# A change to a kernel

A Trainium2 kernel in raw Bass. Each change is traced through the code before it is run; then its result is given, and at the end why.

## The inputs

From the reference program:

~~~python
D_MODEL = 1024
BATCH = 1
SEQ = 1024
DEPTH = 2
DEC_BATCH = 8
DEC_SEQ = 8
PAST_LEN = 1024
PAGE_SIZE = 128
RWKV_HEAD = 64
RWKV_HEADS = D_MODEL // RWKV_HEAD
DECAY_LORA = 64
ICL_LORA = 64
GN_EPS = 64e-5
ATT_HEAD_DIM = 64
ATT_HEADS = D_MODEL // ATT_HEAD_DIM
ATT_KV_HEADS = 4
ATT_GROUP = ATT_HEADS // ATT_KV_HEADS
WINDOW = 128
BLOCK = WINDOW
ATT_SCALE = ATT_HEAD_DIM ** -0.5
NEG = -1e30
N_A = (DEPTH + 1) // 2
N_B = DEPTH // 2
ALPHA = (2 * DEPTH) ** 0.25
BETA = (8 * DEPTH) ** -0.25
LN_EPS = 1e-5
kernel_name = 'rwkv7_swa_sink_alibi_deepnorm_step'
_drawn_inputs = setup_inputs
def setup_inputs(seed: int = 0) -> dict:
    key = jax.random.key(seed)
    ks = jax.random.split(key, 26)
    f32 = jnp.float32
    D, H, N = D_MODEL, RWKV_HEADS, RWKV_HEAD
    HQ, HKV = ATT_HEADS * ATT_HEAD_DIM, ATT_KV_HEADS * ATT_HEAD_DIM
    wb = min(WINDOW, PAST_LEN)
    nrm = lambda k, shape, s: s * jax.random.normal(k, shape, f32)
    att_cols = jnp.concatenate([jnp.ones((HQ + HKV,), f32), jnp.full((HKV,), BETA, f32), jnp.ones((HQ,), f32)])
    return {
        'x_prompt': nrm(ks[0], (BATCH, SEQ, D), 1.0),
        'x_sample': nrm(ks[1], (DEC_BATCH, DEC_SEQ, D), 1.0),
        'state_wkv': nrm(ks[2], (N_A, DEC_BATCH, H, N, N), 0.3),
        'state_shift': nrm(ks[3], (N_A, DEC_BATCH, D), 1.0),
        'cache_win_k': nrm(ks[4], (N_B, DEC_BATCH, wb, ATT_KV_HEADS, ATT_HEAD_DIM), 1.0),
        'cache_win_v': nrm(ks[5], (N_B, DEC_BATCH, wb, ATT_KV_HEADS, ATT_HEAD_DIM), 1.0),
        'ln_g': 1.0 + nrm(ks[6], (DEPTH, D), 0.05),
        'ln_b': nrm(ks[7], (DEPTH, D), 0.02),
        'rwkv_mu': jax.random.uniform(ks[8], (N_A, 6, D), f32),
        'rwkv_w_in': nrm(ks[9], (N_A, 4, D, D), D ** -0.5) * jnp.array([1.0, 1.0, BETA, 1.0], f32)[None, :, None, None],
        'rwkv_w0': jax.random.uniform(ks[10], (N_A, D), f32, -6.0, 1.0),
        'rwkv_w1': nrm(ks[11], (N_A, D, DECAY_LORA), D ** -0.5),
        'rwkv_w2': nrm(ks[12], (N_A, DECAY_LORA, D), 0.5 * DECAY_LORA ** -0.5),
        'rwkv_a0': nrm(ks[13], (N_A, D), 0.3),
        'rwkv_a1': nrm(ks[14], (N_A, D, ICL_LORA), D ** -0.5),
        'rwkv_a2': nrm(ks[15], (N_A, ICL_LORA, D), 0.5 * ICL_LORA ** -0.5),
        'rwkv_k_k': 0.85 + nrm(ks[16], (N_A, D), 0.05),
        'rwkv_k_a': 1.0 + nrm(ks[17], (N_A, D), 0.05),
        'rwkv_r_k': nrm(ks[18], (N_A, H, N), 0.1),
        'rwkv_gn_g': 1.0 + nrm(ks[19], (N_A, D), 0.05),
        'rwkv_gn_b': nrm(ks[20], (N_A, D), 0.02),
        'rwkv_w_out': nrm(ks[21], (N_A, D, D), BETA * D ** -0.5),
        'att_w_in': nrm(ks[22], (N_B, D, 2 * HQ + 2 * HKV), D ** -0.5) * att_cols,
        'att_sinks': nrm(ks[23], (N_B, ATT_HEADS), 1.0),
        'att_w_out': nrm(ks[24], (N_B, HQ, D), BETA * HQ ** -0.5),
    }
def setup_inputs(seed=0):
    import zlib
    import numpy as np
    out = dict(_drawn_inputs(seed))
    spreads = {}
    factors = {'rwkv_r_k': 3.05, 'rwkv_gn_g': 6.909, 'rwkv_gn_b': 26.897, 'att_sinks': 63.059}
    for name, (base, spread) in spreads.items():
        noise = np.random.default_rng([zlib.crc32(name.encode()), seed]).standard_normal(out[name].shape)
        drawn = base * np.exp(spread * noise) if base else spread * noise
        out[name] = __import__('jax').numpy.asarray(drawn.astype(out[name].dtype))
    for name, factor in factors.items():
        out[name] = (out[name] * factor).astype(out[name].dtype)
    return out
~~~

## The kernel

This version passes the check below. Parts that the changes do not touch are left out, as marked.

~~~python
# ... lines 1 to 3 stand in the diff
from concourse import mybir
F32 = mybir.dt.float32
F32R = mybir.dt.float32r
ALU = mybir.AluOpType
ACT = mybir.ActivationFunctionType
AX = mybir.AxisListType.X
D = 1024
DT = D // 128
SEQ, NB, NT = 1024, 8, 8
N = SEQ + NB * NT
TILES = SEQ // 128
H, HD = 16, 64
C = 64
KVH, G = 4, 4
WIN = 128
# ... lines 19 to 26 left out
class Tensors:
    def __init__(self, nc, stage, group=None):
        self.nc, self.stage, self.stack, self.sems = nc, stage, ExitStack(), []
        self.group = group
    def __enter__(self):
        return self
    def __exit__(self, *e):
        if self.group is not None:
            self.group.sems += self.sems
        elif self.sems:
            self.nc.clear_and_free_semaphores(self.sems)
            self.nc.all_engine_barrier()
        self.stack.close()
    def sb(self, name, *shape, dtype=F32):
        return self.stack.enter_context(self.nc.sbuf_tensor(f"{self.stage}_{name}", list(shape), dtype))
    def ps(self, name, *shape):
        return self.stack.enter_context(self.nc.psum_tensor(f"{self.stage}_{name}", list(shape), F32))
    def sem(self, name):
        self.sems.append(self.nc.alloc_semaphore(f"{self.stage}_{name}"))
        return self.sems[-1]
def held(eng, sem, value, turns):
    eng.wait_ge(sem, value)
    eng.sem_inc(turns, 1)
def both(ap):
# ... lines 51 to 66 stand in the diff
        sigma, reset = m.sb("sigma", 128, N), m.sb("reset", 128, N)
        decay = m.sb("decay", 128, 2, 3, N)
        step_size = m.sb("step_size", 128, 2, N)
# ... lines 70 to 85 stand in the diff
        vec, bonused, dotted, dots_kept = (m.sem(x) for x in ("vec", "bonused", "dotted", "dots_kept"))
        r_loaded, early_stored, late_stored, reset_loaded, shift_copied = (m.sem(x) for x in (
            "r_loaded", "early_stored", "late_stored", "reset_loaded", "shift_copied"))
        V, R, K, G_ = range(4)
        JOBS = 4 * DT
        MIX = {"v": (0, 2), "g": (1, 3), "w": (2, 4), "r": (3, 0), "a": (4, 5), "k": (5, 1)}
        MIX_AT = {1: ("g", 0), 2: ("g", 4), 3: ("w", 0), 4: ("w", 4), 6: ("r", 0), 7: ("r", 4),
                  9: ("a", 0), 10: ("a", 4), 12: ("k", 0), 13: ("k", 4)}
        LORA_AT = {5: ("w", 0), 11: ("a", 1)}
        VEC = 8
# ... lines 96 to 101 stand in the diff
            return tile.rearrange("p (h k c) -> p h k c", h=2, k=2)
        with nc.Block() as block:
            @block.sync
            def _(sp):
                def load_weights(n):
                    if n >= 2:
                        sp.wait_ge(w_split, n - 1)
                    sp.dma_start(wt[:, n % 2], a["w_in"][n // DT][n % DT]).then_inc(w_loaded[n % 2], 16)
# ... lines 110 to 122 left out
                def load_r(j):
                    sp.wait_ge(r_stored[j % 2], 16 * (j // 2 + 1))
                    if j == 0:
                        sp.wait_ge(split, DT * 3)
                    else:
                        sp.wait_ge(vec, VEC * (j - 1) + 3)
                    sp.dma_start(r_in[:], scr["r"][j]).then_inc(r_loaded, 16)
                def store_early(j):
                    sp.wait_ge(vec, VEC * j + 4)
                    store_tiles(sp, scr["kr"][:, :, 1], j, outs[:, 1], early_stored)
                    store_tiles(sp, scr["bk"][:, :, 1], j, outs[:, 3], early_stored)
                def store_late(j):
                    sp.wait_ge(vec, VEC * j + 8)
# ... lines 136 to 149 stand in the diff
                load_lora2(1)
                sp.dma_start(outp["shift"], a["x_last"]).then_inc(shift_copied, 16)
                for n in range(JOBS):
                    j = n - K * DT
                    if n + 2 < JOBS:
                        load_weights(n + 2)
                    if n in MIX_AT and MIX_AT[n][0] == "g":
                        for d in range(MIX_AT[n][1], MIX_AT[n][1] + 4):
                            sp.wait_ge(mixed, mix_done("g", d))
                            sp.dma_start(scr["xg"][d], xs[:, d, :]).then_inc(mix_stored, 16)
                    if 2 <= n < DT + 2:
                        store_values(n - 2)
                    if DT < n <= 2 * DT:
                        sp.wait_ge(evacuated, 3 * n)
                        sp.dma_start(scr["r"][n - DT - 1], out[:, (n - 1) % 2]).then_inc(r_stored[(n - 1) % 2], 16)
                    if n == 2 * DT - 1:
                        sp.wait_ge(mixed, mix_done("k", DT - 1))
# ... lines 167 to 185 stand in the diff
                sp.wait_ge(early_stored, 64 * DT)
                sp.wait_ge(late_stored, 64 * DT)
                sp.wait_ge(shift_copied, 16)
            @block.gpsimd
            def _(pool):
                for j in range(DT):
                    pool.wait_ge(decayed, 3 * j + 1)
                    prompt, sample = both(decay[:, j % 2, 1])
# ... lines 194 to 196 left out
            def _(pe):
                def turn_values(n):
                    s = n % 2
                    if n == 0:
                        pe.wait_ge(small_loaded, SMALLS)
                    pe.wait_ge(evacuated, 3 * n + 3)
                    for k in range(2):
                        for t in range(4):
                            cols = slice(512 * k + 128 * t, 512 * k + 128 * t + 128)
                            mm = pe.transpose(acc[:, s, k, 128 * t:128 * t + 128], out[:, s, cols], ident[:])
                        mm.then_inc(v_turned, 1)
                    pe.transpose(acc[0:64, s, 2, 0:128], out[:, s, SEQ:N], ident[:]).then_inc(v_turned, 1)
                def lora1_step(name, l, d):
# ... lines 210 to 212 left out
                    for k in range(2):
                        for h in range(2):
                            cols = slice(HALF_N * h + HALF_K * k, HALF_N * h + HALF_K * k + HALF_K)
# ... lines 216 to 237 left out
                def dot_products(j):
                    pe.wait_ge(bonused, j + 1)
                    pe.wait_ge(lora_kept, 4 * min(j + 2, DT))
                    for t in range(TILES + 1):
                        n = min(128, N - 128 * t)
                        mm = pe.matmul(side[0:n, 0, HALF_K + 2 * t:HALF_K + 2 * t + 2], bonus[:, 128 * t:128 * t + n], headpick[:], start=True, stop=True)
                    mm.then_inc(dotted, 1)
                def step(n, d):
                    phase, i, s = n // DT, n % DT, n % 2
                    if d == 0:
                        pe.wait_ge(w_split, n + 1)
                        if n >= 2:
                            pe.wait_ge(evacuated, 3 * (n - 1))
                            if n - 2 < DT:
                                pe.wait_ge(v_kept, 3 * (n - 1))
                            elif K * DT <= n - 2 < G_ * DT:
                                pe.wait_ge(logged, 2 * (n - 1 - K * DT))
                    if i == 0:
                        pe.wait_ge(rounded, DT * phase + d + 1)
                    for q, (w, r) in enumerate(((w_high, high), (w_low, high), (w_high, low))):
                        if i == 0 and q == 2:
                            pe.wait_ge(split, DT * phase + d + 1)
                        for k, (n0, width) in enumerate(PARTS):
                            mm = pe.matmul(acc[:, s, k, 0:width], w[:, s, d, :], r[:, d, n0:n0 + width], start=d == 0 and q == 0, stop=d == DT - 1 and q == 2)
                            if d == DT - 1 and q == 2:
# ... lines 263 to 273 stand in the diff
                        if 0 <= j < DT and d < 4:
# ... lines 275 to 282 stand in the diff
                    q, place = MIX[name]
                    if name == "v":
                        act.wait_ge(x_loaded[d], 16)
                    elif name == "g":
                        act.wait_ge(split, d + 1)
                    elif name == "w":
                        act.wait_ge(mix_stored, 16 * DT)
                    elif name == "r":
                        act.wait_ge(hid_acc, 1)
                    elif name == "a":
                        act.wait_ge(split, DT + d + 1)
# ... lines 294 to 297 left out
                    prompt, sample = both(xs[:, d, :])
                    act.activation(prompt, xpad[:, d, 0:SEQ], ACT.Copy, scale=factor).then_inc(scaled, 1)
                    act.activation(sample, pad[:, :, 0:NT], ACT.Copy, scale=factor).then_inc(scaled, 1)
                def round_tokens(phase, d):
                    at = DT * phase + d
                    if phase:
                        if d < DT - 1:
                            act.wait_ge(freed, (DT - 1) * (phase - 1) + d + 1)
# ... lines 306 to 313 stand in the diff
                    act.activation(high[:, d, :], src, ACT.Copy).then_inc(rounded, 1)
                def round_weights(n):
                    act.wait_ge(w_loaded[n % 2], 16 * (n // 2 + 1))
                    if n >= 2:
                        act.wait_ge(acc_made, 3 * (n - 1))
                    act.activation(w_high[:, n % 2], wt[:, n % 2], ACT.Copy).then_inc(w_rounded, 1)
                def evacuate(n):
                    s, before = n % 2, n - 2
                    if 0 <= before < DT:
                        act.wait_ge(v_turned, 3 * (before + 1))
# ... lines 324 to 338 left out
                def keep_lora(j, p):
# ... lines 340 to 352 left out
                    dst = two((sigma[:], step_size[:, j % 2])[l])[:, :, k, :]
                    act.activation(dst, side[:, :, 0:HALF_K], ACT.Sigmoid, bias=(w0, a0)[l][:, j:j + 1]).then_inc(lora_kept, 1)
                def square_keys(j):
                    act.wait_ge(evacuated, 3 * (K * DT + j) + 3)
                    if j:
                        act.wait_ge(summed, 3 * j)
                    act.activation(square[:], out[:, j % 2], ACT.Square, scale=k_k[:, j:j + 1]).then_inc(squared, 1)
# ... lines 360 to 373 left out
                def decays(j):
                    now, before, inverse = (decay[:, j % 2, k] for k in range(3))
                    act.wait_ge(scanned, j + 1)
                    if j >= 2:
                        act.wait_ge(vec, VEC * (j - 1))
                    act.activation(before[:, 1:N], now[:, 0:N - 1], ACT.Exp, scale=DECAY).then_inc(decayed, 1)
# ... lines 380 to 386 left out
                round_weights(0)
                for d in range(1, DT):
# ... lines 389 to 401 stand in the diff
                        round_weights(n + 1)
                    if n - 1 in LORA_AT:
                        keep_hidden(LORA_AT[n - 1][1])
                    if n in MIX_AT:
                        for d in range(MIX_AT[n][1], MIX_AT[n][1] + 4):
                            scale(MIX_AT[n][0], d)
                    if n in (DT - 1, 2 * DT - 1):
                        for d in range(DT - 1):
                            round_tokens(n // DT + 1, d)
# ... lines 411 to 417 stand in the diff
                            keep_lora(j, 2)
# ... lines 419 to 425 left out
                            decays(j)
# ... lines 427 to 434 stand in the diff
                    q, place = MIX[name]
# ... lines 436 to 438 left out
                    o, x = both(xs[:, d, :]), (xpad[:, d, 1:1 + SEQ], pad[:, :, 1:1 + NT])
                    for k in range(2):
                        dve.wait_ge(scaled, 2 * (DT * q + d) + k + 1)
# ... lines 442 to 448 stand in the diff
                    dve.wait_ge(acc_made, 3 * (n - 1))
                    dve.tensor_copy(w_high[:, n % 2], wt[:, n % 2]).then_inc(w_copied, 1)
                def rest_of_weights(n):
                    first, last = K * DT + 1, G_ * DT + 1
                    if first <= n <= last:
                        dve.wait_ge(w_copied, n - first + 1)
                    else:
                        dve.wait_ge(w_rounded, n + 1 if n < first else n - last + first)
                    dve.tensor_tensor(w_low[:, n % 2], wt[:, n % 2], w_high[:, n % 2].bitcast(F32), ALU.subtract).then_inc(w_split, 1)
# ... lines 458 to 466 left out
                def keep_dots(j):
                    dve.wait_ge(dotted, j + 1)
                    src = side[:, 0, HALF_K:HALF_K + 2 * TILES + 2].rearrange("p (t h) -> p t h", h=2)
# ... lines 470 to 511 left out
                def decay_keys(j):
                    at = VEC * j
                    dve.wait_ge(ones_set, 2 * j + 2)
                    dve.wait_ge(vec, at + 6)
                    dve.tensor_tensor(kt, kt, decay[:, j % 2, 1], ALU.mult).then_inc(vec, 1)
                    dve.tensor_tensor(bh, bh, decay[:, j % 2, 2], ALU.mult).then_inc(vec, 1)
                dve.wait_ge(mu_loaded, 16)
                dve.tensor_scalar(rest_mu[:], mu[:], -1.0, 1.0, ALU.mult, ALU.add).then_inc(mu_made, 1)
# ... lines 520 to 523 left out
                rest_of_weights(0)
                for d in range(1, DT):
# ... lines 526 to 532 stand in the diff
                        rest_of_tokens(n // DT, DT - 1)
                    if n == G_ * DT:
                        for d in range(4, DT):
# ... lines 536 to 548 stand in the diff
                            rest_of_tokens(n // DT + 1, d)
# ... lines 550 to 563 stand in the diff
                            decay_keys(j - 1)
                    if n == G_ * DT - 1:
                        for d in range(4):
                            rest_of_tokens(G_, d)
                dve.wait_ge(dots_kept, DT)
                chunks = keep["bonus"][:, 0:2 * TILES, :].rearrange("p (t q) j -> p t q j", q=2)
                for q in range(2):
                    for h in range(2):
                        src = dots[64 * q:64 * q + 64, 0:TILES, :].rearrange("p t (j h) -> p t j h", h=2)[:, :, :, h]
                        dve.tensor_copy(chunks[64 * h:64 * h + 64, :, q, :], src).then_inc(dots_kept, 1)
                for h in range(2):
                    src = dots[0:64, TILES:TILES + 1, :].rearrange("p t (j h) -> p t j h", h=2)[:, :, :, h]
                    dve.tensor_copy(keep["bonus"][64 * h:64 * h + 64, 2 * TILES:2 * TILES + 1, :], src).then_inc(dots_kept, 1)
def store_tiles(eng, dram, j, row, stored):
    tiles = dram.shape[2]
# ... lines 579 to 591 stand in the diff
        state, state_end = m.sb("state", 128, 2, DT, 64), m.sb("state_end", 128, DT, 64)
        z, u = m.sb("z", 128, DT, 64), m.sb("u", 128, DT, 64)
        y2, y3 = (m.sb(x, 128, DT, 64) for x in ("y2", "y3"))
# ... lines 595 to 616 stand in the diff
        solving, solved_wide, below_made, inv_turned = (m.sem(x) for x in (
            "solving", "solved_wide", "below_made", "inv_turned"))
# ... lines 619 to 624 left out
        own_made, own_kept, own_scaled, own_ended, u_owned, v_owned, own_s, own_done = (m.sem(x) for x in (
            "own_made", "own_kept", "own_scaled", "own_ended", "u_owned", "v_owned", "own_s", "own_done"))
# ... lines 627 to 636 stand in the diff
            return c // 2, slice(64 * (c % 2), 64 * (c % 2) + 64)
        def over_heads(mask):
# ... lines 639 to 641 left out
        def inverse(c, k):
            return inv[:, c % 2, 512 * k:512 * k + 512].rearrange("p (j n) -> p j n", j=DT)
# ... lines 644 to 651 left out
        with nc.Block() as block:
            @block.sync
            def _(sp):
                def load_operands(c):
                    t, cols = place(c)
                    if c >= 2:
                        sp.wait_ge(rows_made, 2 * (c - 1))
                    sp.dma_start(bk[:, c % 2], scr["bk"][t, :, :, :, cols]).then_inc(bk_loaded[c % 2], 16)
                    if c >= 4:
                        sp.wait_ge(y_made, c - 3)
                    sp.dma_start(kr[:, c % 4], scr["kr"][t, :, :, :, cols]).then_inc(kr_loaded[c % 4], 16)
                def load_values(c):
                    if c >= 3:
                        sp.wait_ge(y_made, c - 2)
                        sp.wait_ge(bonus_made, 2 * (c - 2))
                    sp.dma_start(v_rows[:, c % 3], scr["vt"][c]).then_inc(v_loaded[c % 3], 16)
                def load_gate(c):
                    t, cols = place(c)
                    if c >= 2:
                        sp.wait_ge(y_gated, c - 1)
                    sp.dma_start(gate[:, c % 2], scr["g"][t, :, :, cols]).then_inc(gate_loaded[c % 2], 16)
                def store_gated(c):
# ... lines 674 to 684 stand in the diff
                    if live(i + 1):
                        load_values(i + 1)
                    if i == 1:
                        sp.dma_start(s_sample[:], a["s_sample"]).then_inc(s_loaded, 16)
                    if i == TILES:
                        ahead(sp)
# ... lines 691 to 1157 left out
HALF = D // 2
# ... lines 1159 to 1165 left out
        high, low = parts
        work, gain, shift, ident = lines["work"], lines["gain"], lines["shift"], lines["ident"]
        sums, less_mean, squares, root, scale = (m.sb(x, 128, ROW_TILES) for x in ("sums", "less_mean", "squares", "root", "scale"))
        eps = m.sb("eps", 128, 1)
# ... lines 1170 to 1174 left out
        w_high, w_low, r_high, r_low = (m.sem(x) for x in ("w_high", "w_low", "r_high", "r_low"))
        acc_made, added, summed, centred, squared, rooted, inverted, gained, normed = (m.sem(x) for x in (
            "acc_made", "added", "summed", "centred", "squared", "rooted", "inverted", "gained", "normed"))
# ... lines 1178 to 1273 left out
                def round_weights(half, tiles):
                    act.wait_ge(w_raw_loaded, 16 * (half + 1))
                    for d in tiles:
                        act.activation(w[half][0][:, d, :], w_raw[:, d, :], ACT.Copy).then_inc(w_high, 1)
# ... lines 1278 to 1326 left out
                def rest_of_weights(half, tiles):
                    for d in tiles:
                        dve.wait_ge(w_high, DT * half + d + 1)
                        dve.tensor_tensor(w[half][1][:, d, :], w_raw[:, d, :], w[half][0][:, d, :].bitcast(F32), ALU.subtract).then_inc(w_low, 1)
# ... lines 1331 to 1388 left out
def attention_projections(nc, group, a, scr, tables, parts, wt, weights, out, sample):
    m = Tensors(nc, "qkvg", group)
    r_high, r_low = parts
    w_high, w_low = weights
    w_loaded, stored = ([m.sem(f"{x}{i}") for i in range(2)] for x in ("loaded", "stored"))
    w_rounded, w_split, acc_made, evacuated, dve_turns = (m.sem(x) for x in ("w_rounded", "w_split", "acc_made", "evacuated", "dve_turns"))
    phases = (("aq", 0, DT), ("ak", DT, 2), ("av", DT + 2, 2))
    GATE = DT + 4
    JOBS = GATE + DT
# ... lines 1398 to 1479 left out
    return {"load_first": load_first, "sync": sync, "split_first": split_first, "vector": vector, "tensor": tensor, "scalar": scalar,
            "pool": sample["pool"]}
# ... lines 1482 to 1485 left out
    score, prob_t, v_rows, k_new, v_new = more_room
    sink, top, low, sums, extra, recip = columns
    caches_loaded, new_loaded, zeroed, widened, stored = (m.sem(x) for x in ("caches_loaded", "new_loaded", "zeroed", "widened", "stored"))
    v_turned, v_kept, scored, biased, vec, raised, p_turned, p_kept, mixed, o_kept = (m.sem(x) for x in (
        "v_turned", "v_kept", "scored", "biased", "vec", "raised", "p_turned", "p_kept", "mixed", "o_kept"))
# ... lines 1491 to 1494 left out
        for name, dst in caches:
# ... lines 1496 to 1502 left out
        for name, dst in (("ak", k_new), ("av", v_new)):
# ... lines 1504 to 1544 left out
        def values(j):
            pe.wait_ge(p_kept, NB // 2)
            if j:
                pe.wait_ge(o_kept, NB)
            for b in range(NB):
                o = banks[b // 4][:, 128 * (b % 4):128 * (b % 4) + 128]
                pe.matmul(o, v_all[:, b, 128 * j:128 * j + 128], prob_t[:, b, 0, :], start=True, stop=False)
                mm = pe.matmul(o, v_rows[0:NEW, 128 * j:128 * j + 128], prob_t[0:NEW, b, 1, :], start=False, stop=True)
            mm.then_inc(mixed, 1)
# ... lines 1554 to 1616 left out
def attention(nc, group, a, scr, outp, o, tables, o_sample, ahead):
    with Tensors(nc, "att", group) as m:
        q_in, keys = m.sb("q_in", 128, 2, DT, 128), m.sb("keys", 128, KVH, 4 * 128)
        v_in, gate = m.sb("v_in", 128, 2, 2, 128), m.sb("gate", 128, 2, DT, 128)
        v_rows = m.sb("v_rows", 128, 2, 256)
        bias, sink, ident, small_loaded = (tables[x] for x in ("bias", "sink", "ident", "loaded"))
# ... lines 1623 to 1625 left out
        top, low, sums, extra = (m.sb(x, 128, H) for x in ("top", "low", "sums", "extra"))
# ... lines 1627 to 1631 left out
        gate_loaded = [m.sem(f"gate_loaded{i}") for i in range(2)]
# ... lines 1633 to 1643 left out
        with nc.Block() as block:
# ... lines 1645 to 1699 left out
                def values(b, i):
                    pe.wait_ge(p_kept, 4 * b + 2 * i + 2)
                    if b:
                        pe.wait_ge(gated, 8 * (b - 1) + 4 * i + 4)
                    for s, k in enumerate(blocks(b)):
                        for e in range(2):
                            g = 2 * i + e
                            mm = pe.matmul(pv[64 * e:64 * e + 64, i, :], v_rows[:, k % 2, 64 * g:64 * g + 64], prob_t[:, g, s, :],
                                           start=s == 0, stop=k == b)
                    mm.then_inc(mixed, 1)
# ... lines 1710 to 1757 left out
            def _(dve):
# ... lines 1759 to 1783 left out
                def gate_group(b, g):
# ... lines 1785 to 1787 left out
                    for h in range(2):
                        p = slice(64 * h, 64 * h + 64)
                        src = pv[64 * (g % 2):64 * (g % 2) + 64, g // 2, :].rearrange("p (j h n) -> p j h n", j=2, h=2)[:, :, h, :]
# ... lines 1791 to 1814 left out
_OUTS = {
# ... lines 1816 to 1818 left out
def constants():
# ... lines 1820 to 1822 left out
    before, upto = tok[:, None] < tok[None, :], tok[:, None] <= tok[None, :]
# ... lines 1824 to 1844 left out
    reset = np.ones(N)
# ... lines 1846 to 1854 left out
def program(nc, a, outp):
    scr = {}
    for name, tiles in (("g", DT), ("y", DT), ("aq", DT), ("ak", 2), ("av", 2), ("ag", DT)):
        scr[name] = nc.dram_tensor(f"scr_{name}", (TILES + 1, 128, tiles, 128), F32, kind="Internal").ap()
    for name in ("r", "xg"):
        scr[name] = nc.dram_tensor(f"scr_{name}", (DT, 128, N), F32, kind="Internal").ap()
    for name in ("kr", "bk"):
        scr[name] = nc.dram_tensor(f"scr_{name}", (TILES + 1, 128, 2, DT, 128), F32, kind="Internal").ap()
    scr["vt"] = nc.dram_tensor("scr_vt", (2 * TILES + 1, 128, DT, 64), F32, kind="Internal").ap()
# ... lines 1864 to 1876 stand in the diff
            return tuple(t.sb(f"w{half}_{x}", 128, DT, HALF, dtype=F32R) for x in ("high", "low"))
        with Tensors(nc, "one", m) as t:
            second = halves_of_weights(t, 1)
        with Tensors(nc, "two", m) as t:
            low_of_o = t.sb("low", 128, DT, N, dtype=F32R)
        with Tensors(nc, "sample", m) as t:
            room = (t.sb("k_all", 128, NB, 2, WIN), t.sb("v_all", 128, NB, 256), t.sb("wide", 128, 2, NB, 128),
                    t.sb("bias", 128, NB, WIN + NEW), t.sb("q_half", 128, H, NEW))
        o, o_sample = m.sb("o", 128, DT, N), m.sb("o_sample", 128, DT, NEW)
# ... lines 1886 to 1890 left out
        with Tensors(nc, "one_first", m) as t:
            first = halves_of_weights(t, 0)
        with Tensors(nc, "qkvg_room", m) as t:
            wt, out = t.sb("wt", 128, 2, DT, 128), t.sb("out", 128, 2, N)
            weights = tuple(t.sb(f"w_{x}", 128, 2, DT, 128, dtype=F32R) for x in ("high", "low"))
            parts = tuple(t.sb(f"r_{x}", 128, DT, N, dtype=F32R) for x in ("high", "low"))
            follow = attention_projections(nc, m, a, scr, tables, parts, wt, weights, out, sample)
# ... lines 1898 to 1906 left out
        with Tensors(nc, "last", m) as t:
            high = t.sb("high", 128, DT, N, dtype=F32R)
# ... lines 1909 to 1950 left out
    outp = {k: nc.dram_tensor(f"out_{k}", shape, F32, kind="ExternalOutput").ap() for k, shape in _OUTS.items()}
# ... lines 1952 to 1963 left out
~~~

## The check

Each version is built for the chip and then run in the instruction-level simulator with its race detector on. The run must end, and the outputs must be finite and agree with the reference within bounds. A version can fail by a data race, a semaphore race, a deadlock, NaN or inf, wrong values, a read of memory that it has not written, or a refusal by the build. The simulator fills memory that was never written with NaN and refuses most reads of bytes that still belong to an earlier tile.

## Change 1, to the kernel above

~~~diff
--- before.py
+++ after.py
@@ -1,3 +1,4 @@
+import math
 from contextlib import ExitStack
 import numpy as np
 import concourse.bass as bass
@@ -51,16 +52,8 @@
     return ap[:, 0:SEQ], ap[:, SEQ:N].rearrange("p (b t) -> p b t", b=NB)
 HALF_N = N // 2
 HALF_K = N // 4
-def mixed_projections(nc, group, a, scr, keep, outp):
+def mixed_projections(nc, group, a, scr, keep, outp, g_stored, follow):
     with Tensors(nc, "mix", group) as m:
-        mu, rest_mu, w0, a0 = m.sb("mu", 128, 6, DT), m.sb("rest_mu", 128, 6, DT), m.sb("w0", 128, DT), m.sb("a0", 128, DT)
-        k_k, k_a, r_k = m.sb("k_k", 128, DT), m.sb("k_a", 128, DT), m.sb("r_k", 128, DT)
-        headsum, headpick, ident, tiny = m.sb("headsum", 128, 128), m.sb("headpick", 128, 2), m.sb("ident", 128, 128), m.sb("tiny", 128, 1)
-        lora2 = m.sb("lora2", 128, 2, 2, 128)
-        wt, out = m.sb("wt", 128, 2, DT, 128), m.sb("out", 128, 2, N)
-        w_high, w_low = (m.sb(x, 128, 2, DT, 128, dtype=F32R) for x in ("w_high", "w_low"))
-        high, low = (m.sb(x, 128, DT, N, dtype=F32R) for x in ("high", "low"))
-        hidden, dots = m.sb("hidden", 128, 2, HALF_N), m.sb("dots", 128, TILES + 1, H)
         with Tensors(nc, "early") as early:
             xpad, xs = early.sb("xpad", 128, DT, XPAD), early.sb("xs", 128, DT, N)
             v_tokens, lora1 = early.sb("v_tokens", 128, 2, TILES + 1, 128), early.sb("lora1", 128, 2, DT, 64)
@@ -70,16 +63,24 @@
         outs = m.sb("outs", 128, 4, N)
         square, norm, keyed, bonus, r_in = (m.sb(x, 128, N) for x in ("square", "norm", "keyed", "bonus", "r_in"))
         staged = m.sb("staged", 128, 3, N)
+        mu, rest_mu, w0, a0 = m.sb("mu", 128, 6, DT), m.sb("rest_mu", 128, 6, DT), m.sb("w0", 128, DT), m.sb("a0", 128, DT)
+        k_k, k_a, r_k = m.sb("k_k", 128, DT), m.sb("k_a", 128, DT), m.sb("r_k", 128, DT)
+        headsum, headpick, ident, tiny = m.sb("headsum", 128, 128), m.sb("headpick", 128, 2), m.sb("ident", 128, 128), m.sb("tiny", 128, 1)
+        lora2 = m.sb("lora2", 128, 2, 2, 128)
+        wt, out = m.sb("wt", 128, 2, DT, 128), m.sb("out", 128, 2, N)
+        w_high, w_low = (m.sb(x, 128, 2, DT, 128, dtype=F32R) for x in ("w_high", "w_low"))
+        high, low = (m.sb(x, 128, DT, N, dtype=F32R) for x in ("high", "low"))
+        hidden, dots = m.sb("hidden", 128, 2, HALF_N), m.sb("dots", 128, TILES + 1, H)
         acc = m.ps("acc", 128, 2, 3, 512)
         side = m.ps("side", 128, 2, 512)
         mu_loaded, mu_made, small_loaded = m.sem("mu_loaded"), m.sem("mu_made"), m.sem("small_loaded")
         x_loaded = [m.sem(f"x_loaded{d}") for d in range(DT)]
-        w_loaded, l_loaded, r_stored, g_stored, v_stored = ([m.sem(f"{x}{s}") for s in range(2)] for x in (
-            "w_loaded", "l_loaded", "r_stored", "g_stored", "v_stored"))
+        w_loaded, l_loaded, r_stored, v_stored = ([m.sem(f"{x}{s}") for s in range(2)] for x in (
+            "w_loaded", "l_loaded", "r_stored", "v_stored"))
         scaled, mixed, rounded, split, freed = (m.sem(x) for x in ("scaled", "mixed", "rounded", "split", "freed"))
         w_rounded, w_copied, w_split, acc_made, evacuated = (m.sem(x) for x in ("w_rounded", "w_copied", "w_split", "acc_made", "evacuated"))
         v_turned, v_kept, hid_acc, hid_made = (m.sem(x) for x in ("v_turned", "v_kept", "hid_acc", "hid_made"))
-        mix_stored, staged_loaded = m.sem("mix_stored"), [m.sem(f"staged_loaded{k}") for k in range(3)]
+        mix_stored, staged_loaded = m.sem("mix_stored"), [m.sem(f"staged_loaded{d}") for d in range(DT)]
         lora_made, lora_kept, scanned, decayed, ones_set, ends_kept = (m.sem(x) for x in (
             "lora_made", "lora_kept", "scanned", "decayed", "ones_set", "ends_kept"))
         squared, key_scaled, summed, logged, rooted = (m.sem(x) for x in ("squared", "key_scaled", "summed", "logged", "rooted"))
@@ -96,6 +97,7 @@
         smalls = (("lora1", lora1), ("w0", w0), ("a0", a0), ("k_k", k_k), ("k_a", k_a), ("r_k", r_k),
                   ("headsum", headsum), ("headpick", headpick), ("ident", ident), ("tiny", tiny))
         SMALLS = 16 * len(smalls)
+        STAGED = (*(staged[:, k] for k in range(3)), sigma[:], reset[:], *(decay[:, 0, k] for k in range(3)))
         def mix_done(name, d):
             return 2 * (DT * MIX[name][0] + d + 1)
         def two(tile):
@@ -136,14 +138,17 @@
                     store_tiles(sp, scr["kr"][:, :, 0], j, outs[:, 0], late_stored)
                     store_tiles(sp, scr["bk"][:, :, 0], j, outs[:, 2], late_stored)
                 def load_staged(d):
-                    if d >= 3:
-                        sp.wait_ge(split, DT * 3 + d - 2)
-                    sp.dma_start(staged[:, d % 3], scr["xg"][d]).then_inc(staged_loaded[d % 3], 16)
+                    if d == 3:
+                        sp.wait_ge(scanned, DT)
+                    if d == 5:
+                        sp.wait_ge(vec, VEC * (DT - 1))
+                        sp.wait_ge(ends_kept, 2 * (DT - 1))
+                    sp.dma_start(STAGED[d], scr["xg"][d]).then_inc(staged_loaded[d], 16)
                 sp.dma_start(mu[:], a["mu"]).then_inc(mu_loaded, 16)
                 for d in range(DT):
                     sp.dma_start(xpad[:, d, :], a["xpad"][:, d, :]).then_inc(x_loaded[d], 16)
-                    if d == 0 or d == 4:
-                        load_weights(d // 4)
+                    if d == 0 or d == 2:
+                        load_weights(d // 2)
                 for name, dst in smalls:
                     sp.dma_start(dst[:], a[name]).then_inc(small_loaded, 16)
                 load_lora2(0)
@@ -167,19 +172,27 @@
                         sp.dma_start(reset[:], a["reset"]).then_inc(reset_loaded, 16)
                     if 0 <= j < DT:
                         load_r(j)
+                    if j == DT - 1:
+                        for d in (3, 4):
+                            load_staged(d)
                     if 1 <= j <= DT:
                         store_early(j - 1)
                     if 1 <= j < DT - 1:
                         load_lora2(j + 1)
+                    if j == DT - 1:
+                        for d in range(5, DT):
+                            load_staged(d)
                     if 1 <= j <= DT:
                         store_late(j - 1)
                     if n == G_ * DT - 2:
                         sp.wait_ge(mix_stored, 16 * DT)
                         for d in range(3):
                             load_staged(d)
-                    if n == G_ * DT - 1:
-                        for d in range(3, DT):
-                            load_staged(d)
+                    if n == G_ * DT + 2:
+                        for sem, value in ((early_stored, 64 * DT), (late_stored, 64 * DT), (vec, VEC * DT), (ends_kept, 2 * DT),
+                                           (split, 4 * DT), (summed, 3 * DT), (dotted, DT), (scanned, DT), (v_stored[0], 96 * DT // 2), (v_stored[1], 96 * DT // 2)):
+                            sp.wait_ge(sem, value)
+                        follow(sp)
                 for s in range(2):
                     sp.wait_ge(v_stored[s], 96 * DT // 2)
                     sp.wait_ge(r_stored[s], 16 * DT // 2)
@@ -263,11 +276,18 @@
                                 mm.then_inc(acc_made, 1)
                     if i == DT - 1 and d < DT - 1 and phase < G_:
                         mm.then_inc(freed, 1)
-                for n in range(JOBS):
+                for d in range(DT + 3):
+                    if d >= 3:
+                        step(1, d - 3)
+                    if d < DT:
+                        step(0, d)
+                    if d == DT + 1:
+                        turn_values(0)
+                for n in range(2, JOBS):
                     j = n - K * DT
                     for d in range(DT):
                         step(n, d)
-                        if 1 <= n <= DT and d == 4:
+                        if 2 <= n <= DT and d == 4:
                             turn_values(n - 1)
                         if n in LORA_AT:
                             lora1_step(*LORA_AT[n], d)
@@ -275,8 +295,10 @@
                             lora2_piece(j, d)
                         if 1 <= j <= DT and d == 4:
                             sum_heads(j - 1)
-                        if 1 <= j <= DT and d == 6:
+                        if 1 <= j < DT and d == 6:
                             dot_products(j - 1)
+                        if j == DT + 1 and d == 6:
+                            dot_products(DT - 1)
             @block.scalar
             def _(act):
                 def scale(name, d):
@@ -306,8 +328,8 @@
                         else:
                             act.wait_ge(acc_made, 3 * DT * phase)
                     if phase == G_:
-                        act.wait_ge(staged_loaded[d % 3], 16 * (d // 3 + 1))
-                        src = staged[:, d % 3]
+                        act.wait_ge(staged_loaded[d], 16)
+                        src = STAGED[d]
                     else:
                         act.wait_ge(mixed, mix_done("vrk"[phase], d))
                         src = xs[:, d, :]
@@ -389,13 +411,15 @@
                     if d + 1 < DT:
                         scale("v", d + 1)
                     round_tokens(V, d)
-                round_weights(1)
+                    if d == 2:
+                        round_weights(1)
                 for n in range(1, JOBS + 1):
                     j = n - K * DT
                     evacuate(n - 1)
                     if n in (DT, 2 * DT):
                         round_tokens(n // DT, DT - 1)
                     if n == G_ * DT:
+                        square_keys(DT - 1)
                         for d in range(4, DT):
                             round_tokens(G_, d)
                     if not 0 <= j <= DT and n + 1 < JOBS:
@@ -411,7 +435,7 @@
                     if 0 <= j <= DT:
                         if j < DT:
                             keep_lora(j, 0)
-                        if j:
+                        if 1 <= j < DT:
                             square_keys(j - 1)
                         if j < DT:
                             keep_lora(j, 1)
@@ -427,8 +451,6 @@
                     if n == G_ * DT - 1:
                         for d in range(4):
                             round_tokens(G_, d)
-                for s in range(2):
-                    act.wait_ge(g_stored[s], 32 * DT // 2)
             @block.vector
             def _(dve):
                 def mix(name, d):
@@ -442,7 +464,7 @@
                         dve.scalar_tensor_tensor(o[k], x[k], rest_mu[:, place, d:d + 1], o[k], ALU.mult, ALU.add).then_inc(mixed, 1)
                 def rest_of_tokens(phase, d):
                     dve.wait_ge(rounded, DT * phase + d + 1)
-                    src = staged[:, d % 3] if phase == G_ else xs[:, d, :]
+                    src = STAGED[d] if phase == G_ else xs[:, d, :]
                     dve.tensor_tensor(low[:, d, :], src, high[:, d, :].bitcast(F32), ALU.subtract).then_inc(split, 1)
                 def round_weights(n):
                     dve.wait_ge(w_loaded[n % 2], 16 * (n // 2 + 1))
@@ -526,7 +548,8 @@
                     if d + 1 < DT:
                         mix("v", d + 1)
                     rest_of_tokens(V, d)
-                rest_of_weights(1)
+                    if d == 2:
+                        rest_of_weights(1)
                 for n in range(1, JOBS + 1):
                     j = n - K * DT
                     if n in (DT, 2 * DT):
@@ -536,13 +559,13 @@
                             rest_of_tokens(G_, d)
                     if not 0 <= j <= DT and n + 1 < JOBS:
                         rest_of_weights(n + 1)
-                    if n in MIX_AT:
+                    if n in MIX_AT and n > 1:
                         for d in range(MIX_AT[n][1], MIX_AT[n][1] + 2):
                             mix(MIX_AT[n][0], d)
                     if n <= DT:
                         keep_values(n - 1)
                     if n in MIX_AT:
-                        for d in range(MIX_AT[n][1] + 2, MIX_AT[n][1] + 4):
+                        for d in range(MIX_AT[n][1] + (2 if n > 1 else 0), MIX_AT[n][1] + 4):
                             mix(MIX_AT[n][0], d)
                     if n in (DT - 1, 2 * DT - 1):
                         for d in range(DT - 1):
@@ -550,14 +573,18 @@
                     if 0 <= j <= DT:
                         if j == 0:
                             dve.wait_ge(small_loaded, SMALLS)
+                        if j == DT:
+                            round_weights(n + 1)
+                            rest_of_weights(n + 1)
                         if j:
                             key_step(j - 1)
                         if j < DT:
                             scan(j)
                         if j:
                             decay_rows(j - 1)
-                        round_weights(n + 1)
-                        rest_of_weights(n + 1)
+                        if j < DT:
+                            round_weights(n + 1)
+                            rest_of_weights(n + 1)
                         if j:
                             norm_keys(j - 1)
                             keep_dots(j - 1)
@@ -579,13 +606,35 @@
     eng.dma_start(dram[0:TILES].rearrange("t p j n -> p t j n")[:, :, j, :],
                   row[:, 0:SEQ].rearrange("p (t n) -> p t n", t=TILES)).then_inc(stored, 16)
     eng.dma_start(dram[TILES, :, j, 0:NB * NT], row[:, SEQ:N]).then_inc(stored, 16)
-def delta_rule(nc, group, a, scr, keep, outp, ahead):
+def first_of_delta(nc, group, a, scr):
     with Tensors(nc, "delta", group) as m:
-        kr, bk = m.sb("kr", 128, 4, 2, DT, 64), m.sb("bk", 128, 2, 2, DT, 64)
+        m.sb("before", 128, DT, HALF)
+        d = {"kr": m.sb("kr", 128, 4, 2, DT, 64), "bk": m.sb("bk", 128, 2, 2, DT, 64), "v_rows": m.sb("v_rows", 128, 3, DT, 64)}
+        shapes = {"gram_mask": (2, 4, 64), "level_mask": (3, 64), "same_block": (64,), "block_mask": (8,), "row_pick": (8,), "unit8": (8,),
+                  "block_ones": (128,), "ident": (128,), "unit64": (64,), "gn_g": (DT, 64), "gn_b": (DT, 64), "seq_mask": (NB,)}
+        d["consts"] = {name: m.sb(name, 128, *shape) for name, shape in shapes.items()}
+        d["room"] = 8 * DT * 64 + 4 * DT * 64 + 3 * DT * 64 + sum(math.prod(shape) for shape in shapes.values()) + 64
+        d["consts_loaded"] = m.sem("consts_loaded")
+        d["kr_loaded"], d["bk_loaded"] = [m.sem(f"kr_loaded{k}") for k in range(4)], [m.sem(f"bk_loaded{k}") for k in range(2)]
+        d["v_loaded"] = [m.sem(f"v_loaded{k}") for k in range(3)]
+    def load(sp):
+        for c in range(2):
+            cols = slice(64 * c, 64 * c + 64)
+            sp.dma_start(d["bk"][:, c], scr["bk"][0, :, :, :, cols]).then_inc(d["bk_loaded"][c], 16)
+            sp.dma_start(d["kr"][:, c], scr["kr"][0, :, :, :, cols]).then_inc(d["kr_loaded"][c], 16)
+            if c == 0:
+                for name, dst in d["consts"].items():
+                    sp.dma_start(dst[:], a[name]).then_inc(d["consts_loaded"], 16)
+        sp.dma_start(d["v_rows"][:, 0], scr["vt"][0]).then_inc(d["v_loaded"][0], 16)
+    return d, load
+def delta_rule(nc, group, a, scr, keep, outp, first, g_stored, ahead):
+    with Tensors(nc, "delta", group) as m:
+        m.sb("first", 128, first["room"])
+        kr, bk, v_rows = first["kr"], first["bk"], first["v_rows"]
         grams = m.sb("grams", 128, 3, DT, 4, 64)
-        v_rows = m.sb("v_rows", 128, 3, DT, 64)
-        rows, end_diag = m.sb("rows", 128, 2, 2, DT, 64), m.sb("end_diag", 128, DT, 64)
-        inv = m.sb("inv", 128, 2, 2 * DT * 64 + 64)
+        rows, inv = m.sb("rows", 128, 2, 2, DT, 64), m.sb("inv", 128, 2, 2 * DT * 64 + 64)
+        u_own, v_own = m.sb("u_own", 128, NB, DT, 64), m.sb("v_own", 128, NB, DT, 64)
+        end_diag = m.sb("end_diag", 128, DT, 64)
         below, lm = m.sb("below", 128, 3, DT, 64), m.sb("lm", 128, 3, DT, 64)
         small, pick = m.sb("small", 128, DT, 64), m.sb("pick", 128, DT, 64)
         coeff, solved = m.sb("coeff", 128, 8, 8), m.sb("solved", 128, 8, 8)
@@ -595,22 +644,18 @@
         bonus, shifted_bonus = m.sb("bonus", 128, DT, 64), m.sb("shifted_bonus", 128, DT, 64)
         stat = m.sb("stat", 128, 3, DT)
         gate, gated = m.sb("gate", 128, 2, DT, 64), m.sb("gated", 128, 2, DT, 64)
-        gram_mask, level_mask = m.sb("gram_mask", 128, 2, 4, 64), m.sb("level_mask", 128, 3, 64)
-        same_block, block_mask = m.sb("same_block", 128, 64), m.sb("block_mask", 128, 8)
-        row_pick, unit8 = m.sb("row_pick", 128, 8), m.sb("unit8", 128, 8)
-        block_ones, ident, unit64 = m.sb("block_ones", 128, 128), m.sb("ident", 128, 128), m.sb("unit64", 128, 64)
-        gn_g, gn_b, eps = m.sb("gn_g", 128, DT, 64), m.sb("gn_b", 128, DT, 64), m.sb("eps", 128, 1)
-        seq_mask = m.sb("seq_mask", 128, NB)
+        gram_mask, level_mask, same_block, block_mask, row_pick, unit8, block_ones, ident, unit64, gn_g, gn_b, seq_mask = (
+            first["consts"][x] for x in ("gram_mask", "level_mask", "same_block", "block_mask", "row_pick", "unit8", "block_ones", "ident",
+                                         "unit64", "gn_g", "gn_b", "seq_mask"))
+        eps = m.sb("eps", 128, 1)
         s_sample = m.sb("s_sample", 128, DT, NB, 64)
         own_turned = m.sb("own_turned", 128, DT, 2, 64)
-        u_own, v_own = m.sb("u_own", 128, NB, DT, 64), m.sb("v_own", 128, NB, DT, 64)
         lm_bank = m.ps("lm0", 128, 512), m.ps("lm1", 128, 512)
         grown_bank = m.ps("grown0", 128, 512), m.ps("grown1", 128, 512)
         gram_bank = m.ps("gram0", 128, 512), m.ps("gram1", 128, 512)
         chain_bank, wide_bank = m.ps("chain", 128, 512), m.ps("wide", 128, 512)
-        consts_loaded, zeroed = m.sem("consts_loaded"), m.sem("zeroed")
-        kr_loaded, bk_loaded = [m.sem(f"kr_loaded{k}") for k in range(4)], [m.sem(f"bk_loaded{k}") for k in range(2)]
-        v_loaded, gate_loaded = [m.sem(f"v_loaded{k}") for k in range(3)], [m.sem(f"gate_loaded{k}") for k in range(2)]
+        consts_loaded, kr_loaded, bk_loaded, v_loaded = (first[x] for x in ("consts_loaded", "kr_loaded", "bk_loaded", "v_loaded"))
+        zeroed, gate_loaded = m.sem("zeroed"), [m.sem(f"gate_loaded{k}") for k in range(2)]
         y_stored, s_loaded, s_stored = [m.sem(f"y_stored{k}") for k in range(2)], m.sem("s_loaded"), m.sem("s_stored")
         gram_made, gram_kept, small_made, coeff_made, picked, spread = (m.sem(x) for x in (
             "gram_made", "gram_kept", "small_made", "coeff_made", "picked", "spread"))
@@ -627,10 +672,7 @@
         HALVES = (slice(0, 64), slice(64, 128))
         SAMPLE = 2 * TILES
         NORM, SOLVE = 7, 15
-        consts = (("gram_mask", gram_mask), ("same_block", same_block), ("block_mask", block_mask), ("row_pick", row_pick), ("unit8", unit8),
-                  ("level_mask", level_mask), ("block_ones", block_ones), ("ident", ident), ("unit64", unit64),
-                  ("gn_g", gn_g), ("gn_b", gn_b), ("seq_mask", seq_mask))
-        CONSTS = 16 * len(consts)
+        CONSTS = 16 * len(first["consts"])
         def live(c):
             return 0 <= c <= SAMPLE
         def place(c):
@@ -674,11 +716,8 @@
                     t, cols = place(c)
                     sp.wait_ge(y_gated, c + 1)
                     sp.dma_start(scr["y"][t, :, :, cols], gated[:, c % 2]).then_inc(y_stored[c % 2], 16)
-                load_operands(0)
-                for name, dst in consts:
-                    sp.dma_start(dst[:], a[name]).then_inc(consts_loaded, 16)
-                load_operands(1)
-                load_values(0)
+                for s in range(2):
+                    sp.wait_ge(g_stored[s], 32 * DT // 2)
                 for i in range(SAMPLE + 3):
                     if live(i + 2):
                         load_operands(i + 2)
@@ -1864,13 +1903,15 @@
     with Tensors(nc, "all") as m:
         keep = {"bonus": m.sb("bonus", 128, 2 * TILES + 1, DT), "ends": m.sb("ends", 128, DT, SEQ // C),
                 "ends_sample": m.sb("ends_sample", 128, DT, NB)}
-        mixed_projections(nc, None, a, scr, keep, outp)
+        g_stored = [m.sem(f"g_stored{s}") for s in range(2)]
+        first, load_first = first_of_delta(nc, m, a, scr)
+        mixed_projections(nc, None, a, scr, keep, outp, g_stored, load_first)
         with Tensors(nc, "sample_rows", m) as t:
             more_room = (t.sb("score", 128, NB, WIN + NEW), t.sb("prob_t", 128, NB, 2, 128), t.sb("v_rows", 128, 256),
                          t.sb("k_new", 128, 2, NEW), t.sb("v_new", 128, 2, NEW))
         w_raw, w_raw_loaded = m.sb("w_raw", 128, DT, HALF), m.sem("w_raw_loaded")
         w_out_loaded = m.sem("w_out_loaded")
-        delta_rule(nc, None, a, scr, keep, outp, lambda sp: sp.dma_start(w_raw[:], a["w_out"][0]).then_inc(w_out_loaded, 16))
+        delta_rule(nc, None, a, scr, keep, outp, first, g_stored, lambda sp: sp.dma_start(w_raw[:], a["w_out"][0]).then_inc(w_out_loaded, 16))
         x, ident = m.sb("x", 128, ROW_TILES, D), m.sb("ident", 128, 128)
         tables = {"loaded": m.sem("tables_loaded"), "sink": m.sb("sink", 128, H), "ident": ident}
         def halves_of_weights(t, half):
~~~

### Trace

1. The hunks, in order.
- `import math`; `mixed_projections` gains `g_stored`, `follow`.
- The SBUF tensors `mu` … `dots` move behind `staged`, so `early` and `sigma`, `reset`, `decay`, `step_size`, `outs`, `square` … `staged` now start at the stage base.
- `g_stored` moves to the outer group; `staged_loaded` grows to 8 semaphores.
- `STAGED` = three `staged` rows, `sigma`, `reset`, `decay[:, 0, 0..2]`.
- `load_staged` gets new waits; weights 1 load after `xpad` 2.
- SP: staged loads 3, 4 and 5..7 move to `j == DT - 1`; `follow(sp)` at n = 26.
- PE: jobs 0 and 1 interleave; `turn_values(0)` moves; `dot_products(7)` moves to n = 25.
- ACT: `round_weights(1)` earlier, `square_keys(7)` earlier, final `g_stored` wait removed.
- DVE: `rest_of_weights(1)` earlier, mixes of n = 1 after `keep_values(0)`, weights first at j = DT.
- `first_of_delta` allocates `kr`, `bk`, `v_rows`, constants; `delta_rule` pads with `first`, reorders tensors, waits on `g_stored`.

2. Constants. K·DT = 16, G_·DT = 24, so j = n − 16. `j == DT - 1` is n = 23, where `store_early(6)` and `store_late(6)` run. `follow` runs at n = 26.

3. Is `reset` free for `load_staged(4)`? `sp.wait_ge(scanned, DT)` in `load_staged(3)` precedes both loads. `scan(7)` is the eighth scan, and `decays(j)` waits `scanned, j + 1`, so 8 means every scan is complete. The body of `scan` is left out; `sigma` is written by `keep_lora` before the scan that consumes it. DVE issues `scan(7)` at n = 23 after `key_step(6)`, whose `r_in` SP loaded at n = 22. No cycle here.

4. Is `decay[:, 0]` free for loads 5..7? The slot is j % 2, so slot 0 last serves j = 6. `decay_keys(6)` brings `vec` to 56 = `VEC * (DT - 1)`, which is the wait. `ends_kept` 14 covers j = 0..6 at two per j; its producer is left out. The Pool write for j = 6 is waited on by `ones_set, 2 * j + 2` inside `decay_keys(6)`. ACT's `decays(6)` feeds those same DVE operations. `decays(7)` uses slot 1. The wait on 56 covers slot 0.

5. Can `vec` reach 56 while SP sits before `store_late(6)`? `decay_keys(6)` follows `keep_dots(6)`, which needs `dot_products(6)` at PE n = 23, d = 6, unchanged. `store_early(6)` is already issued. `store_late(6)` waits for the same 56, so no new dependency arises.

6. Readers of `STAGED`. ACT waits `staged_loaded[d], 16`, one DMA per semaphore; DVE waits `rounded`. At n = 23 ACT runs `round_tokens(G_, 3)` on `sigma`, whose load waits `scanned` 8. The next writer of `decay[:, 0]` would be j = 8, which does not exist. `keep_lora` runs only for j < 8, and `keep_lora(7)` precedes `scan(7)`.

7. PE interleave. Job 0 uses `acc[:, 0]` (banks 0..2), job 1 `acc[:, 1]` (banks 3..5), so each `start` clears only its own banks. `step(1, 0)` waits `w_split` 2, produced at DVE d = 2 after ACT's `round_weights(1)` at d = 2, which waits only for a DMA. Job 1 reads `high[:, d]` and `low[:, d]` for d ≤ 4 steps behind `step(0, d)`, which held the waits. `acc_made` order: `step(0, 7)` at loop d = 7 gives 1..3, `step(1, 7)` at d = 10 gives 4..6, as before. `turn_values(0)` at d = 9 waits `evacuated` 3 and writes slot 0. `step(2, 0)` still waits `v_kept` 3, and `keep_values(0)` now comes sooner on DVE.

8. `square_keys(7)` earlier on ACT at n = 24: it waits `evacuated` 72, from `evacuate(23)` just before, and `summed` 21, from `sum_heads(6)` at PE n = 23. Both precede. `round_tokens(G_, 7)` waits `acc_made` 72 and loads 5..7, which need only n = 23 work.

9. DVE at n = 24: `round_weights(25)` waits `acc_made` 72 and `w_loaded[1]` for weights 25, issued at the top of SP n = 23 after `w_split` 24. The count of `w_copied` is in order of n, unchanged.

10. `dot_products(7)` at PE n = 25, d = 6. DVE waits `dotted` 8 in `keep_dots(7)` at n = 24. PE needs `w_split` 26 for `step(25, 0)`, from `rest_of_weights(25)`, which step 9 places before `keep_dots(7)`. It needs `evacuated` 72, already met. `bonused` 8 comes before `keep_dots(7)` on DVE, since the old order needed it too. The chain completes. `side` has no other writer after `sum_heads(7)` at n = 24.

11. SP at n = 24 tops with `load_weights(26)` (`w_split` 25), n = 25 with `load_weights(27)` (`w_split` 26), n = 26 with `load_weights(28)` (`w_split` 27). `rest_of_weights(26)` runs at DVE n = 25, after `decay_keys(7)`, and needs ACT's `round_weights(26)`, which waits `acc_made` 75 and weights loaded at n = 24. All reachable; the ten waits then hold values produced by n = 25.

12. Addresses of `follow`'s loads. `first_of_delta` closes its stack, so both stages start at the same base B. `before` is 8·512·4 = 16384 bytes. `room` = 4096 + 2048 + 1536 + constants (512 + 192 + 64 + 24 + 128 + 128 + 64 + 1024 + 8 = 2144) + 64 = 9888 floats = 39552 bytes. But `kr` is 4·2·8·64 = 4096, `bk` 2048, `v_rows` 1536: the sum agrees. The tensors lie at B + 16384 to about B + 55900. In the mix stage one row is 4352 bytes: `sigma` 0–4352, `reset` to 8704, `decay` to 34816, `step_size` to 43520, `outs` to 60928. The loads hit `decay`, `step_size`, `outs` only. Their last accessors are covered by `vec` 64, `ends_kept` 16, `split` 32 (which follows ACT's reads through `rounded`), and both store counts 512. `early` aliases the same bytes; its use ended by `v_stored` and `split`.

13. Does `first` in `delta_rule` cover those bytes? It is allocated at the stage base with 39552 bytes. In `program`, `w_raw = m.sb("w_raw", 128, DT, HALF)` is allocated in the outer group before `delta_rule`, 16384 bytes at B, matching `before`. `more_room` closed beforehand. So `first` spans B + 16384 onward and `grams` starts after it. The 64 spare floats give 256 bytes for alignment: only the three 8-float tensors and `seq_mask` are small, 32 bytes each, and every other size is a multiple of 256. The `w_raw` load overwrites only `before`.

14. DRAM reads in `follow`: `scr["bk"]`, `scr["kr"]` are ordered by `early_stored` and `late_stored` 512, `scr["vt"][0]` by `v_stored`. The load semaphores belong to the outer group, so the mix stage's clear leaves them at 16, the value the later counts assume. `consts_loaded` is waited at the full 192.

15. Removed `g_stored` wait. The gate stores read `out` and may outlive the stage barrier. The semaphore is no longer cleared there. SP waits 128 on both before its loads, but the other engines in `delta_rule` do not wait on `g_stored`. `out` now lies after 21 rows (91392 bytes), smalls (about 1100), `lora2` 2048, `wt` 8192: about B + 102800 to 111500. In `delta_rule`: `first` ends at 55936, `grams` 80512, `rows` 88704, `inv` 97408, `u_own` 113792. So `out` falls inside `u_own`, with margins of 5 KiB and 2 KiB. `u_own` serves the sample chunk, whose operands SP loads after the `g_stored` wait. Whether a zeroing under `zeroed` touches `u_own` at stage start is in lines left out.

16. Weighing. No wait cycle, count mismatch or uncovered overwrite follows from the printed lines. The riskiest new accesses are the early loads over `decay`/`outs`, closed by the ten waits before `follow(sp)`, and the late reads of `out` under `u_own`, closed by `sp.wait_ge(g_stored[s], 32 * DT // 2)`. A race there remains the possible fault. The forecast is a pass.

Verdict before the run: it passes the check (chance of passing: 62 in 100).

### Result

The version passed the check.

## Why change 1 passed

A near version failed with a data race:

~~~text
RaceCondition: Single-core race (core 0)
WRITE(delta_lm) without proper synchronization with prior op READ(mix_out) that updates all_g_stored0 to 128, but this WRITE only waited on all_g_stored0 >= 96. The prior op is SDMA packets on HWDGE queue of Activation (qActDynamicHW) engines 0,1,2,3,4,5,6,7,8,9,10,11,12,13,14,15 (#13 on engine 0).
Prior Instruction I-4031 : ACT DMACopy out=[dt.float32@scr_g_set+1049344:[[1024, 128], [1, 64]]] in=[dt.float32@mix_out_set+1024:[[2176, 128], [1, 64]]] queue=qActDynamicHW mode=Copy oob_is_err=True cce_op=AluOpType.bypass single_packet=False ant_dge_precooked=True  update:S[all_g_stored0]+=16
[cut]
~~~

From that version to this one:

~~~diff
--- before.py
+++ after.py
@@ -633,6 +633,7 @@
         kr, bk, v_rows = first["kr"], first["bk"], first["v_rows"]
         grams = m.sb("grams", 128, 3, DT, 4, 64)
-        rows, end_diag = m.sb("rows", 128, 2, 2, DT, 64), m.sb("end_diag", 128, DT, 64)
-        inv = m.sb("inv", 128, 2, 2 * DT * 64 + 64)
+        rows, inv = m.sb("rows", 128, 2, 2, DT, 64), m.sb("inv", 128, 2, 2 * DT * 64 + 64)
+        u_own, v_own = m.sb("u_own", 128, NB, DT, 64), m.sb("v_own", 128, NB, DT, 64)
+        end_diag = m.sb("end_diag", 128, DT, 64)
         below, lm = m.sb("below", 128, 3, DT, 64), m.sb("lm", 128, 3, DT, 64)
         small, pick = m.sb("small", 128, DT, 64), m.sb("pick", 128, DT, 64)
@@ -650,5 +651,4 @@
         s_sample = m.sb("s_sample", 128, DT, NB, 64)
         own_turned = m.sb("own_turned", 128, DT, 2, 64)
-        u_own, v_own = m.sb("u_own", 128, NB, DT, 64), m.sb("v_own", 128, NB, DT, 64)
         lm_bank = m.ps("lm0", 128, 512), m.ps("lm1", 128, 512)
         grown_bank = m.ps("grown0", 128, 512), m.ps("grown1", 128, 512)
~~~

The change removes ACT's closing `act.wait_ge(g_stored[s], 32 * DT // 2)` and moves `g_stored` to the outer group. The gate stores, DMAs that read `out`, may therefore still run when `delta_rule` starts. Only SP waits for them, at the head of its block.

The rule comes from the message: a write to those bytes must be ordered behind the full count of 128. The Trainium skill, "DMA: Bandwidth & Descriptors", agrees: a DMA is finished only when its whole increment has arrived.

In the near version `lm` spans bytes 105600 to 111744 from the stage base (103 to 109 KiB) and overlaps `out` (about 107600 to 116300, or 105 to 114 KiB). The message names this pair: `WRITE(delta_lm)` against `READ(mix_out)` by I-4031, ordered only behind 96.

The passing version puts `u_own, v_own = m.sb("u_own", 128, NB, DT, 64), ...` right after `inv`. Then `u_own` spans bytes 97408 to 113792 and `v_own` 113792 to 130176; together they cover all of `out`, and `lm` moves beyond it. Their writers are not printed; likely they belong to the sample chunk, whose operands SP loads only after `sp.wait_ge(g_stored[s], 32 * DT // 2)`.

In the original kernel ACT's wait stood before the stage barrier, so any layout was safe.

On a chip. No chip run of this version is shown, and a pass in the simulator leaves that open.

The trace in hindsight. Step 15 decided it: it looked for the tensor that lies over `out` and named SP's `g_stored` wait, though it placed `out` wrongly.

Step 12: "512 + 192 + 64 + 24 + 128 + 128 + 64 + 1024 + 8 = 2144" sums correctly, giving `room` 9888 floats. In step 15 the figures "`inv` 97408, `u_own` 113792" stand: `inv` is 2·1088·4 = 8704 bytes, and 88704 + 8704 = 97408. Its place for `out` is false: 22 rows precede it (95744 bytes), not 21, and the small tensors take about 1600 bytes, not 1100. So `out` spans about 107600 to 116300 and runs past `u_own` into `v_own`; the stated margins do not hold, and step 16, which names `u_own` alone, inherits the error.

The result settles the doubt in step 15 about an early zeroing of `u_own`: the detector saw none unordered. Steps 3, 4, 10 and 15 rested on left-out bodies or unprinted padding.

To carry over. When a stage's final wait on its DMA stores moves to one engine of the next stage, add up SBUF offsets to find which new tensor lies over the stores' source. Check that every write to those bytes, on each engine, is ordered behind the full semaphore count.
